# A change to a kernel

A Trainium2 kernel in raw Bass. Each change is traced through the code before it is run; then its result is given, and at the end why.

## The inputs

From the reference program:

~~~python
D_MODEL = 1024
BATCH = 1
SEQ = 256
DEPTH = 1
M_HEADS = 4
M_DQK = 128
M_DV = 128
M_CHUNK = 64
CONV_W = 4
F_HEADS = 8
F_DH = 64
Q_BLOCK = 128
N_EXPERTS = 32
TOP_K = 4
D_FF = D_MODEL
SWIGLU_ALPHA = 1.702
SWIGLU_LIMIT = 7.0
MOE_BLOCK = 256
DN_ALPHA = (2.0 * DEPTH) ** 0.25
DN_BETA = (8.0 * DEPTH) ** -0.25
LN_EPS = 1e-5
M_W = M_HEADS * M_DV
F_W = F_HEADS * F_DH
MQK_W = 2 * M_HEADS * M_DQK
MQK_OFF = 0
MV_OFF = MQK_OFF + MQK_W
MO_OFF = MV_OFF + M_W
MI_OFF = MO_OFF + M_W
MF_OFF = MI_OFF + M_HEADS
FQ_OFF = MF_OFF + M_HEADS
FK_OFF = FQ_OFF + F_W
FV_OFF = FK_OFF + F_W
FF_OFF = FV_OFF + F_W
GM_OFF = FF_OFF + F_HEADS
GF_OFF = GM_OFF + D_MODEL
IN_COLS = GF_OFF + D_MODEL
SPLIT_IDX = (MV_OFF, MO_OFF, MI_OFF, MF_OFF, FQ_OFF, FK_OFF, FV_OFF, FF_OFF, GM_OFF, GF_OFF)
kernel_name = "hybrid_mlstm_fox_moe_deepnorm"
_drawn_inputs = setup_inputs
def setup_inputs(seed: int = 0) -> dict:
    key = jax.random.key(seed)
    ks = jax.random.split(key, 20)
    L, D, E, F = DEPTH, D_MODEL, N_EXPERTS, D_FF
    def nrm(k, shape, scale):
        return jax.random.normal(k, shape, jnp.float32) * scale
    col_scale = np.ones((IN_COLS,), np.float32)
    col_scale[MV_OFF:MV_OFF + M_W] = DN_BETA
    col_scale[FV_OFF:FV_OFF + F_W] = DN_BETA
    b_off = np.zeros((IN_COLS,), np.float32)
    b_off[MF_OFF:MF_OFF + M_HEADS] = np.linspace(3.0, 6.0, M_HEADS)
    b_off[FF_OFF:FF_OFF + F_HEADS] = np.linspace(1.0, 5.0, F_HEADS)
    x = nrm(ks[0], (BATCH, SEQ, D), 1.0)
    w_in = nrm(ks[1], (L, D, IN_COLS), D ** -0.5) * jnp.asarray(col_scale)
    b_in = nrm(ks[2], (L, IN_COLS), 0.02) + jnp.asarray(b_off)
    m_conv_w = nrm(ks[3], (L, CONV_W, MQK_W), CONV_W ** -0.5)
    m_conv_b = nrm(ks[4], (L, MQK_W), 0.02)
    m_norm_g = 1.0 + nrm(ks[5], (L, M_W), 0.02)
    w_bm = nrm(ks[6], (L, M_W, D), DN_BETA * M_W ** -0.5)
    w_bf = nrm(ks[7], (L, F_W, D), DN_BETA * F_W ** -0.5)
    w_o = nrm(ks[8], (L, D, D), DN_BETA * D ** -0.5)
    ln1_g = 1.0 + nrm(ks[9], (L, D), 0.02)
    ln1_b = nrm(ks[10], (L, D), 0.02)
    w_router = nrm(ks[11], (L, D, E), D ** -0.5)
    b_router = nrm(ks[12], (L, E), 0.01)
    w_gu = nrm(ks[13], (L, E, D, 2 * F), DN_BETA * D ** -0.5)
    b_gu = nrm(ks[14], (L, E, 2 * F), 0.02)
    w_dn = nrm(ks[15], (L, E, F, D), DN_BETA * F ** -0.5)
    b_dn = nrm(ks[16], (L, E, D), 0.02)
    ln2_g = 1.0 + nrm(ks[17], (L, D), 0.02)
    ln2_b = nrm(ks[18], (L, D), 0.02)
    return {"x": x, "w_in": w_in, "b_in": b_in, "m_conv_w": m_conv_w, "m_conv_b": m_conv_b,
            "m_norm_g": m_norm_g, "w_bm": w_bm, "w_bf": w_bf, "w_o": w_o,
            "ln1_g": ln1_g, "ln1_b": ln1_b, "w_router": w_router, "b_router": b_router,
            "w_gu": w_gu, "b_gu": b_gu, "w_dn": w_dn, "b_dn": b_dn,
            "ln2_g": ln2_g, "ln2_b": ln2_b}
def setup_inputs(seed=0):
    import zlib
    import numpy as np
    out = dict(_drawn_inputs(seed))
    spreads = {}
    factors = {'m_conv_b': 8.0,
     'm_norm_g': 31.057,
     'b_router': 6.943,
     'b_gu': 8.0,
     'b_dn': 6.31,
     'ln2_g': 23.808,
     'ln2_b': 24.01,
     'w_bf': 3.361}
    for name, (base, spread) in spreads.items():
        noise = np.random.default_rng([zlib.crc32(name.encode()), seed]).standard_normal(out[name].shape)
        drawn = base * np.exp(spread * noise) if base else spread * noise
        out[name] = __import__('jax').numpy.asarray(drawn.astype(out[name].dtype))
    for name, factor in factors.items():
        out[name] = (out[name] * factor).astype(out[name].dtype)
    return out
~~~

## The kernel

This version passes the check below. Parts that the changes do not touch are left out, as marked.

~~~python
from contextlib import ExitStack
import concourse.bass as bass
# ... lines 3 to 8 stand in the diff
ACT = mybir.ActivationFunctionType
AX = mybir.AxisListType
P = 128
D = 1024
T = 256
TT = T // P
KC = D // P
M_HEADS, M_D = 4, 128
F_HEADS, F_D = 8, 64
# ... lines 18 to 27 left out
NEG = -1e30
# ... lines 29 to 42 stand in the diff
    ["N0", "V0"], ["B2", "V1"], ["N1", "V2"], ["B3", "V3"], ["N2"], ["N3"], [], [], [], [], [], [],
]
PARAM_ROWS = dict(mqk=0, mo=8, fq=12, fk=16, gm=20, gf=28, cw=36, cb=68, ng=76)
N_PARAM = 80
def build(nc, x, w_in, b_in, m_conv_w, m_conv_b, m_norm_g, w_bm, w_bf, w_o, ln1_g, ln1_b,
          w_router, b_router, w_gu, b_gu, w_dn, b_dn, ln2_g, ln2_b, out):
    with ExitStack() as ctx:
        def sb(name, shape, dt=F32):
            return ctx.enter_context(nc.sbuf_tensor(name, shape, dt))
# ... lines 52 to 68 stand in the diff
        maskT = sb("maskT", [P, P], BF16)
        maskS = sb("maskS", [P, P], BF16)
        identb = sb("identb", [P, P], BF16)
        ones_b = sb("ones_b", [P, P], BF16)
        below = sb("below", [P, P], BF16)
        upto3 = sb("upto3", [32, 3, 32], BF16)
        start64 = sb("start64", [32, 32], BF16)
# ... lines 76 to 88 stand in the diff
        fkz = fk_words.rearrange("p (b t) -> p b t", t=T)
        ln_g, ln_b = fk_words[:, 0:D], fk_words[:, D:2 * D]
        moe_at = at[0]
# ... lines 92 to 97 stand in the diff
        sel = take(F_HEADS * P).rearrange("p (h m) -> p h m", m=P)
# ... lines 99 to 109 stand in the diff
        param_raw = d_words[0:N_PARAM, 0:P]
        tmp_rows = d_words[0:64, 512:512 + 4 * T].rearrange("p (k t) -> p k t", t=T)
        hml_words = take(1024)
# ... lines 113 to 119 stand in the diff
        negmax = small[:, 0:32]
# ... lines 121 to 124 left out
        hrstd = small[:, 144:152]
# ... lines 126 to 129 left out
        colT = take(TT * 64).rearrange("p (a r) -> p a r", a=TT)
        em = take(8).rearrange("p (a h) -> p a h", a=TT)
        assert at[0] <= ARENA, at[0]
        at[0] = moe_at
# ... lines 134 to 143 left out
        at[0] = route_at
# ... lines 145 to 175 left out
        items_end = sb("items_end", [1, E], I32)
        last_item = sb("last_item", [1, E], I32)
        x_in = sem("x_in"); wg_in = sem("wg_in"); par_in = sem("par_in"); gb_in = sem("gb_in")
# ... lines 179 to 196 stand in the diff
        hf_sb = sem("hf_sb"); dec_sb = sem("dec_sb"); ptm_sb = sem("ptm_sb"); num_sb = sem("num_sb")
        hvar = sem("hvar"); hstd = sem("hstd"); hn_sb = sem("hn_sb"); gates_sig = sem("gates_sig"); hm_sb = sem("hm_sb")
        y_sb = sem("y_sb"); var1 = sem("var1"); std1 = sem("std1"); h1_sb = sem("h1_sb")
        hT_v = sem("hT_v"); hT_a = sem("hT_a"); lgmax = sem("lgmax"); gexp_sb = sem("gexp_sb")
        mask_sb = sem("mask_sb"); nb_sb = sem("nb_sb"); gpg_sb = sem("gpg_sb"); gpgT_sb = sem("gpgT_sb"); own_sb = sem("own_sb")
        tables = sem("tables")
        v_chain = sem("v_chain"); a_chain = sem("a_chain")
        pick_sb = sem("pick_sb"); gated_sb = sem("gated_sb"); selb_sb = sem("selb_sb")
        glu_sb = sem("glu_sb"); sig_sb = sem("sig_sb"); act_sb = sem("act_sb"); moe_v = sem("moe_v")
        xg_sb = sem("xg_sb"); actT_sb = sem("actT_sb"); gatedT_sb = sem("gatedT_sb"); ydn_sb = sem("ydn_sb")
        var2 = sem("var2"); std2 = sem("std2"); fin_sb = sem("fin_sb")
        def chunks(w):
            return w.rearrange("(c p) n -> p c n", p=P)
        def rows(v):
            return v.rearrange("(r p) -> r p", p=P)
        win = w_in[0]
        bin_ = b_in[0]
        block = ctx.enter_context(nc.Block())
        @block.sync
# ... lines 216 to 221 stand in the diff
                sp.dma_start(gbias[dst:dst + n, :], bin_[src:src + n].rearrange("(p a) -> p a", a=1)).then_inc(gb_in, 16)
            for name, src in (("mqk", bin_[MQK:MQK + 1024]), ("mo", bin_[MO:MO + 512]), ("fq", bin_[FQ:FQ + 1024]),
                              ("gm", bin_[GM:GM + 2048]), ("cw", m_conv_w[0].rearrange("j n -> (j n)")),
                              ("cb", m_conv_b[0]), ("ng", m_norm_g[0])):
# ... lines 226 to 243 stand in the diff
            for tt in range(TT):
                sp.dma_start(vm[:, tt, :, 0:M_D], bin_[MV:MV + 512].rearrange("(a h d) -> a h d", a=1, h=M_HEADS)
# ... lines 246 to 265 stand in the diff
                        w_gu[0][bass.ds(e, 1), k * P:(k + 1) * P, :].rearrange("a p n -> p (a n)")
                    sp.dma_start(slot[k], src).then_inc(slot_in[k], 16)
                else:
                    f0 = (k - GU_SLOTS) * 2 * P
# ... lines 270 to 280 stand in the diff
                for k in range(RING):
                    sp.wait_ge(released, last * RING + (k + 1))
                    load_slot(k, e)
            sp.wait_ge(h1_sb, 2 * TT)
            sp.dma_start(ln_g, ln2_g[0:1, :].to_broadcast([P, D])).then_inc(ln2_in, 16)
            sp.dma_start(ln_b, ln2_b[0:1, :].to_broadcast([P, D])).then_inc(ln2_in, 16)
            for tt in range(TT):
                sp.wait_ge(fin_sb, tt + 1)
# ... lines 289 to 293 left out
            def link(ins):
                count[0] += 1
                ins.then_inc(pool_chain, 1)
                pool.wait_ge(pool_chain, count[0])
# ... lines 298 to 353 left out
        def _(pe):
# ... lines 355 to 361 left out
            pe.wait_ge(consts, 1)
            pe.wait_ge(x_in, 16 * TT)
# ... lines 364 to 406 stand in the diff
                    pe.wait_ge(proj_sb, 12)
                    pe.wait_ge(rows_sb, 1)
                    pe.wait_ge(consts, 2)
                    pe.wait_ge(col_sb, 1)
# ... lines 411 to 453 left out
            def numerators(hd):
# ... lines 455 to 462 left out
                pe.matmul(o[:, T:T + M_D + 1], w[:, P:T], vm[:, 0, hd, :], start=True, stop=False)
                pe.matmul(o[:, T:T + M_D + 1], w[:, T:T + P], vm[:, 1, hd, :], start=False, stop=True).then_inc(N_ps, 1)
            kinds = {"S": scores, "T": turn, "V": values, "B": decay, "N": numerators}
# ... lines 466 to 504 stand in the diff
                for g in range(2):
# ... lines 506 to 609 left out
        def _(sc):
            count = [0]
            def link(ins):
# ... lines 613 to 631 stand in the diff
                if b >= 2:
# ... lines 633 to 643 stand in the diff
                sc.wait_ge(max_sb, u + 1)
                if u >= 2:
                    sc.wait_ge(T_ps, u - 1)
                for j in range(len(heads)):
                    last = sc.activation(pr[:, u % 2, j * n:(j + 1) * n], bank[2 + u % 2][:, j * n:(j + 1) * n], ACT.Exp,
                                         bias=negmax[:, 4 * u + j:4 * u + j + 1],
                                         accum_out=rsum[:, 4 * u + j:4 * u + j + 1])
                last.then_inc(exp_sb, 1)
            def decay_exp(hd):
                sc.wait_ge(B_ps, hd + 1)
                if hd >= 2:
                    sc.wait_ge(ptm_sb, hd - 1)
# ... lines 656 to 672 stand in the diff
            for tt in range(TT):
                sc.wait_ge(hT_ps, 2 * tt + 2)
                sc.copy(hT[:, 4:8, tt * P:(tt + 1) * P], bank[5 + 2 * tt][:, :].rearrange("p (c t) -> p c t", t=P)).then_inc(hT_a, 1)
            for tt in range(TT):
                sc.wait_ge(lgmax, tt + 1)
                sc.activation(gexp[:, tt, :], lg[:, tt, :], ACT.Exp, bias=ntop[:, tt:tt + 1]).then_inc(gexp_sb, 1)
# ... lines 679 to 684 left out
            with sc.Fori(0, n) as i:
# ... lines 686 to 691 left out
                sc.wait_ge(released, i * RING + RING)
                sc.copy(ydn, bank[2][:, :]).then_inc(ydn_sb, 1)
            sc.wait_ge(var2, 1)
            sc.activation(lrstd, lrstd, ACT.Sqrt).then_inc(std2, 1)
        @block.vector
        def _(v):
            count = [0]
            def link(ins):
# ... lines 700 to 726 stand in the diff
                    v.wait_ge(qk_sb, b - 1)
                cw = PARAM_ROWS["cw"]
                u, o = upad[:, b % 2, :], cv[:, b % 2, :]
# ... lines 730 to 737 left out
            def silu(b):
                v.wait_ge(csig, b + 1)
                v.scalar_tensor_tensor(out=qk[:, b, :], in0=cv[:, b % 2, :], scalar=1.0 if b < 4 else M_D ** -0.5,
# ... lines 741 to 770 stand in the diff
                v.wait_ge(S_ps, u + 1)
                link(v.tensor_reduce(negmax[:, 4 * u:4 * u + k],
                                     bank[2 + u % 2][:, :].rearrange("p (k n) -> p k n", k=k), AX.X, ALU.max))
                v.tensor_scalar(negmax[:, 4 * u:4 * u + k], negmax[:, 4 * u:4 * u + k], -1.0, None, ALU.mult).then_inc(max_sb, 1)
# ... lines 775 to 818 left out
            dest = [mo[:, b, :] for b in range(4)] + [gm[:, b, :] for b in range(8)] + [gf[:, b, :] for b in range(8)]
            pcol = [8 + b for b in range(4)] + [20 + b for b in range(8)] + [28 + b for b in range(8)]
# ... lines 821 to 828 stand in the diff
                if k == 15:
                    v.wait_ge(hstd, 1)
                    link(v.reciprocal(hrstd, hrstd))
                    for tt in range(TT):
                        for hd in range(M_HEADS):
                            j = tt * M_HEADS + hd
# ... lines 835 to 853 stand in the diff
# ... lines 854 to 856 left out
            for tt in range(TT):
                for j in range(2):
                    v.wait_ge(mix_ps, 2 * tt + j + 1)
# ... lines 860 to 993 left out
~~~

## The check

Each version is built for the chip and then run in the instruction-level simulator with its race detector on. The run must end, and the outputs must be finite and agree with the reference within bounds. A version can fail by a data race, a semaphore race, a deadlock, NaN or inf, wrong values, a read of memory that it has not written, or a refusal by the build. The simulator fills memory that was never written with NaN and refuses most reads of bytes that still belong to an earlier tile. The race detector takes semaphore waits and drains, with what follows from them, as order. Queue order serves between TensorE's matmuls and transposes, except in the row-tile case below; on another engine it does not order a compute instruction's write after an earlier compute instruction's read, whatever the distance. It also counts as data races, when nothing orders them, two engines on one PSUM bank and 32-partition quadrant, reads included; two matmuls from different row tiles of one tiling mode into one bank and quadrant; and two Pool instructions in which different Q7 cores both read or both write the same 16 partitions, the cores being counted from each operand's start partition. A wait on an engine's compute instruction covers its earlier compute instructions. Most reads of SBUF or PSUM bytes last written under another tensor's name are refused, padding included.

## Change 1, to the kernel above

~~~diff
--- before.py
+++ after.py
@@ -3,6 +3,7 @@
 from concourse import mybir
 F32 = mybir.dt.float32
 BF16 = mybir.dt.bfloat16
+F32R = mybir.dt.float32r
 I32 = mybir.dt.int32
 U32 = mybir.dt.uint32
 ALU = mybir.AluOpType
@@ -29,14 +30,30 @@
 MQK, MV, MO, MI, MF, FQ, FK, FV, FF, GM, GF = 0, 1024, 1536, 2048, 2052, 2056, 2568, 3080, 3592, 3600, 4624
 GROUPS = [MQK, MQK + 512, MV, FQ, FK, FV, MO, GM, GM + 512, GF, GF + 512]
 TOKEN_MAJOR = {2, 5}
-REGION = [0, 1, 2, 3, 4, 5, 0, 1, 2, 3, 0, 4, 5, 1, 2]
 W_BM, W_BF, W_O0, W_O1 = 11, 12, 13, 14
+RAW_REGIONS = 3
 REGIONS = 6
 RWORDS = KC * 512
 ARENA = 21660
 SLOT_WORDS = 2 * D_FF
 RING = 2 * REGIONS
 GU_SLOTS = KC
+SPLITS = 4
+TAIL = ["Y0", "Y1", "Y2", "O0", "Y3", "O1", "Y4", "O2", "Y5", "O3", "Y6", "Y7", "O4", "O5", "O6", "O7"]
+TAIL_AT = 4 * len(GROUPS)
+N_SPLIT = TAIL_AT + len(TAIL)
+BLOCK_UNIT, BLOCK_BANK = [], []
+for _g in range(len(GROUPS)):
+    if _g in TOKEN_MAJOR:
+        BLOCK_UNIT += [4 * _g + 3] * TT
+        BLOCK_BANK += [6, 7]
+    else:
+        BLOCK_UNIT += [4 * _g + q for q in range(4)]
+        BLOCK_BANK += [0, 1, 0, 1]
+def tail_unit(name):
+    return TAIL_AT + TAIL.index(name)
+def last_unit(n):
+    return 4 * n + 3 if n < 11 else tail_unit({W_BM: "Y7", W_BF: "Y7", W_O0: "O3", W_O1: "O7"}[n])
 UNITS = [(1, [2 * u, 2 * u + 1]) for u in range(4)] + [(0, [0, 1, 2, 3]), (0, [4, 5, 6, 7])]
 STEPS = [
     ["S0"], ["S1"], ["T0", "S2"], ["T1", "S3"], ["T2", "S4"], ["T3", "S5"], ["T4", "B0"], ["T5", "B1"],
@@ -52,17 +69,45 @@
         def sem(name):
             return ctx.enter_context(nc.semaphore(name))
         bank = [ctx.enter_context(nc.psum_tensor(f"bank{b}", [P, 512], F32)) for b in range(8)]
+        with ExitStack() as early:
+            early.enter_context(nc.sbuf_tensor("below_split", [P, RAW_REGIONS * RWORDS], F32))
+            split = early.enter_context(nc.sbuf_tensor("split", [P, (REGIONS - RAW_REGIONS) * RWORDS], F32R))
+            heads_split = early.enter_context(nc.sbuf_tensor("heads_split", [P, 5120], F32R))
         ring = sb("ring", [P, REGIONS * RWORDS])
+        arena = sb("arena", [P, ARENA])
+        at = [0]
+        def parts(words, n, t):
+            w = n * t
+            return [words[:, k * w:(k + 1) * w].rearrange("p (b t) -> p b t", t=t) for k in range(2)]
+        x_hi, x_lo = parts(split[:, 0:2 * KC * T], KC, T)
+        y_hi, y_lo = x_hi, x_lo
+        w_split = [split[:, 2 * KC * T + 2 * KC * P * k:2 * KC * T + 2 * KC * P * (k + 1)] for k in range(SPLITS)]
+        hm_hi, hm_lo = parts(heads_split[:, 0:2048], 4, T)
+        hf_hi, hf_lo = parts(heads_split[:, 3072:5120], 4, T)
         def region(n):
-            r = REGION[n]
-            return ring[:, r * RWORDS:(r + 1) * RWORDS]
-        wblk = [region(n).rearrange("p (c n) -> p c n", n=512) for n in range(11)]
-        wbm_sb = region(W_BM).rearrange("p (c n) -> p c n", n=D)
-        wbf_sb = region(W_BF).rearrange("p (c n) -> p c n", n=D)
-        wo_sb = [region(n).rearrange("p (c n) -> p c n", n=512) for n in (W_O0, W_O1)]
+            at_ = (n % RAW_REGIONS) * RWORDS
+            return ring[:, at_:at_ + RWORDS]
+        def raw_pieces(k):
+            if k < TAIL_AT:
+                g, q = k // 4, k % 4
+                w = region(g).rearrange("p (c n) -> p c n", n=512)
+                return g, [w[:, 2 * q:2 * q + 2, :] if g in TOKEN_MAJOR else w[:, :, q * P:(q + 1) * P]]
+            kind, f = TAIL[k - TAIL_AT][0], int(TAIL[k - TAIL_AT][1])
+            if kind == "Y":
+                return W_BF, [region(n).rearrange("p (c n) -> p c n", n=D)[:, :, f * P:(f + 1) * P] for n in (W_BM, W_BF)]
+            n = W_O0 + f // 4
+            return n, [region(n).rearrange("p (c n) -> p c n", n=D)[:, f % 4, :]]
+        def split_pieces(k, part):
+            w = w_split[k % SPLITS][:, part * KC * P:(part + 1) * KC * P]
+            if k < TAIL_AT and k // 4 in TOKEN_MAJOR:
+                return [w.rearrange("p (c n) -> p c n", n=512)]
+            if k < TAIL_AT:
+                return [w.rearrange("p (c n) -> p c n", n=P)]
+            if TAIL[k - TAIL_AT][0] == "Y":
+                return [w[:, b * 512:(b + 1) * 512].rearrange("p (c n) -> p c n", n=P) for b in range(2)]
+            return [w]
         slot = [ring[:, k * SLOT_WORDS:(k + 1) * SLOT_WORDS] for k in range(RING)]
         h = sb("h", [P, TT, D])
-        hT = sb("hT", [P, KC, T])
         bias3 = sb("bias3", [96, 3 * D], BF16)
         ident = sb("ident", [P, P])
         aident = sb("aident", [P, P])
@@ -76,13 +121,10 @@
         param = sb("param", [P, N_PARAM])
         gbias = sb("gbias", [P, 1])
         wr = sb("wr", [P, KC, E])
-        arena = sb("arena", [P, ARENA])
-        at = [0]
         def take(words):
             at[0] += words
             return arena[:, at[0] - words:at[0]]
         qk = take(2048).rearrange("p (b t) -> p b t", t=T)
-        hmT = qk[:, 0:4, :]
         fqT = take(1024).rearrange("p (b t) -> p b t", t=T)
         hfT = fqT
         fk_words = take(2048)
@@ -92,6 +134,8 @@
         gm = take(2048).rearrange("p (b t) -> p b t", t=T)
         gf = take(2048).rearrange("p (b t) -> p b t", t=T)
         mo = take(1024).rearrange("p (b t) -> p b t", t=T)
+        hmT = mo
+        hT = gf
         moe_end, route_at = at[0], at[0]
         vm = take(TT * M_HEADS * (M_D + 1)).rearrange("p (a h d) -> p a h d", a=TT, h=M_HEADS)
         fv = take(TT * 512).rearrange("p (a n) -> p a n", a=TT)
@@ -99,11 +143,11 @@
         route_end = at[0]
         pt_words = take(6 * 512)
         PT = pt_words.rearrange("p (u n) -> p u n", n=512)
-        yT = pt_words[:, 0:2048].rearrange("p (b t) -> p b t", t=T)
         bias_raw = pt_words[0:96, :]
         p_words = take(1024)
         pr = p_words.rearrange("p (b n) -> p b n", n=512)
         wg = p_words[:, 0:KC * 96].rearrange("p (c n) -> p c n", n=96)
+        ones256 = p_words[0:64, KC * 96:KC * 96 + T]
         d_words = take(4 * 384)
         dec = d_words[:, 0:768].rearrange("p (b n) -> p b n", n=384)
         ptm = d_words[:, 768:1536].rearrange("p (b n) -> p b n", n=384)
@@ -113,7 +157,6 @@
         hml = hml_words.rearrange("p (a h d) -> p a h d", a=TT, h=M_HEADS)
         cv = hml_words[:, 0:512].rearrange("p (b t) -> p b t", t=T)
         sg_c = hml_words[:, 512:1024].rearrange("p (b t) -> p b t", t=T)
-        ones256 = sg_c[0:64, 0, :]
         rowpack, rowM, rowF = take(T), take(T), take(T)
         upad = take(2 * (T + 4)).rearrange("p (b t) -> p b t", b=2)
         small = take(256)
@@ -179,18 +222,20 @@
         bias_in = sem("bias_in"); vb_in = sem("vb_in"); wr_in = sem("wr_in"); br_in = sem("br_in")
         ln1_in = sem("ln1_in"); ln2_in = sem("ln2_in")
         blk_in = [sem(f"blk_in{n}") for n in range(15)]
+        hi_sb = sem("hi_sb"); lo_sb = sem("lo_sb"); unit_used = sem("unit_used")
         slot_in = [sem(f"slot_in{k}") for k in range(RING)]
         out_done = sem("out_done")
         consts = sem("consts"); pool_chain = sem("pool_chain"); wg_zero = sem("wg_zero")
         bias3_done = sem("bias3_done"); iotas = sem("iotas")
         xT_ps = sem("xT_ps"); par_ps = sem("par_ps"); gate_ps = sem("gate_ps"); col_ps = sem("col_ps")
-        proj_ps = sem("proj_ps"); S_ps = sem("S_ps"); T_ps = sem("T_ps"); V_ps = sem("V_ps")
-        B_ps = sem("B_ps"); N_ps = sem("N_ps"); hm_ps = sem("hm_ps"); y_ps = sem("y_ps"); mix_ps = sem("mix_ps")
+        S_ps = sem("S_ps"); T_ps = sem("T_ps"); V_ps = sem("V_ps")
+        B_ps = sem("B_ps"); N_ps = sem("N_ps"); hm_ps = sem("hm_ps"); mix_ps = sem("mix_ps")
         hT_ps = sem("hT_ps"); lg_ps = sem("lg_ps"); cnt_ps = sem("cnt_ps"); end_ps = sem("end_ps")
         gpgT_ps = sem("gpgT_ps"); item_ps = sem("item_ps")
         released = sem("released")
         scat_ps = sem("scat_ps"); xg_ps = sem("xg_ps"); tr_ps = sem("tr_ps"); dn_ps = sem("dn_ps")
-        xT_v = sem("xT_v"); xT_a = sem("xT_a"); par_sb = sem("par_sb"); u_sb = sem("u_sb"); qk_sb = sem("qk_sb")
+        x_hi_sb = sem("x_hi_sb"); x_lo_sb = sem("x_lo_sb"); xT_a = sem("xT_a"); hf_hi_sb = sem("hf_hi_sb")
+        hf_lo_sb = sem("hf_lo_sb"); hm_hi_sb = sem("hm_hi_sb"); hm_lo_sb = sem("hm_lo_sb"); par_sb = sem("par_sb"); u_sb = sem("u_sb"); qk_sb = sem("qk_sb")
         proj_sb = sem("proj_sb"); logexp = sem("logexp"); z_sb = sem("z_sb"); rows_sb = sem("rows_sb")
         col_sb = sem("col_sb"); em_sb = sem("em_sb"); conv_sb = sem("conv_sb"); csig = sem("csig")
         max_sb = sem("max_sb"); exp_sb = sem("exp_sb"); prob_sb = sem("prob_sb"); PT_sb = sem("PT_sb")
@@ -216,6 +261,14 @@
         def _(sp):
             for tt in range(TT):
                 sp.dma_start(h[:, tt, :], x[0, tt * P:(tt + 1) * P, :]).then_inc(x_in, 16)
+            def load_block(n):
+                if n < 11:
+                    sp.dma_start(region(n).rearrange("p (c n) -> p c n", n=512),
+                                 chunks(win[:, GROUPS[n]:GROUPS[n] + 512])).then_inc(blk_in[n], 16)
+                else:
+                    src = {W_BM: w_bm[0], W_BF: w_bf[0], W_O0: w_o[0][0:512, :], W_O1: w_o[0][512:D, :]}[n]
+                    sp.dma_start(region(n).rearrange("p (c n) -> p c n", n=D), chunks(src)).then_inc(blk_in[n], 16)
+            load_block(0)
             sp.wait_ge(wg_zero, 1)
             for dst, src, n in ((0, MF, 4), (32, FF, 8), (64, MI, 4)):
                 sp.dma_start(wg[:, :, dst:dst + n], chunks(win[:, src:src + n])).then_inc(wg_in, 16)
@@ -226,18 +279,8 @@
                 r = PARAM_ROWS[name]
                 src = rows(src)
                 sp.dma_start(param_raw[r:r + src.shape[0], :], src).then_inc(par_in, 16)
-            def load_block(n):
-                if n < 11:
-                    sp.dma_start(wblk[n], chunks(win[:, GROUPS[n]:GROUPS[n] + 512])).then_inc(blk_in[n], 16)
-                elif n == W_BM:
-                    sp.dma_start(wbm_sb, chunks(w_bm[0])).then_inc(blk_in[n], 16)
-                elif n == W_BF:
-                    sp.dma_start(wbf_sb, chunks(w_bf[0])).then_inc(blk_in[n], 16)
-                else:
-                    j = n - W_O0
-                    sp.dma_start(wo_sb[j], chunks(w_o[0][:, j * 512:(j + 1) * 512])).then_inc(blk_in[n], 16)
-            for n in range(2):
-                load_block(n)
+            load_block(1)
+            load_block(2)
             for g in range(3):
                 sp.dma_start(bias_raw[32 * g:32 * g + 32, 0:2 * D], b_gu[0]).then_inc(bias_in, 16)
                 sp.dma_start(bias_raw[32 * g:32 * g + 32, 2 * D:3 * D], b_dn[0]).then_inc(bias_in, 16)
@@ -246,20 +289,16 @@
                              .to_broadcast([P, M_HEADS, M_D])).then_inc(vb_in, 16)
                 sp.dma_start(fv[:, tt, :], bin_[FV:FV + 512].rearrange("(a n) -> a n", a=1)
                              .to_broadcast([P, 512])).then_inc(vb_in, 16)
-            for n in range(2, 6):
+            sp.dma_start(wr[:, :, :], chunks(w_router[0])).then_inc(wr_in, 16)
+            def load_when_split(n):
+                sp.wait_ge(lo_sb, last_unit(n - RAW_REGIONS) + 1)
                 load_block(n)
-            sp.dma_start(wr[:, :, :], chunks(w_router[0])).then_inc(wr_in, 16)
-            done_after = {0: 4, 1: 8, 2: 10, 3: 14, 4: 18, 5: 20, 6: 24, 7: 28, 8: 32, 9: 36, 10: 40}
-            for n in (6, 7, 8, 9, W_BM, W_BF, 10, W_O0, W_O1):
-                before = max(m for m in range(n) if REGION[m] == REGION[n])
-                sp.wait_ge(proj_ps, done_after[before])
-                load_block(n)
-            sp.wait_ge(S_ps, len(UNITS))
-            sp.dma_start(ln_g, ln1_g[0:1, :].to_broadcast([P, D])).then_inc(ln1_in, 16)
-            sp.dma_start(ln_b, ln1_b[0:1, :].to_broadcast([P, D])).then_inc(ln1_in, 16)
+            for n in range(3, W_O1):
+                load_when_split(n)
             sp.wait_ge(N_ps, M_HEADS)
             sp.wait_ge(V_ps, 4)
             sp.dma_start(br, b_router[0:1, :].to_broadcast([P, E])).then_inc(br_in, 16)
+            load_when_split(W_O1)
             def load_slot(k, e):
                 if k < GU_SLOTS:
                     src = w_gu[0, e, k * P:(k + 1) * P, :] if isinstance(e, int) else \
@@ -270,11 +309,19 @@
                     src = chunks(w_dn[0, e, f0:f0 + 2 * P, :]) if isinstance(e, int) else \
                         w_dn[0][bass.ds(e, 1), f0:f0 + 2 * P, :].rearrange("a (c p) n -> p (a c) n", p=P)
                     sp.dma_start(slot[k].rearrange("p (c n) -> p c n", n=D), src).then_inc(slot_in[k], 16)
-            for slots, signal, value in (((6, 7), proj_ps, 36), ((0, 1), proj_ps, 40), ((8, 9, 10, 11), y_ps, KC),
-                                         ((2, 3, 4, 5), mix_ps, 4)):
-                sp.wait_ge(signal, value)
-                for k in slots:
+            for n in (W_BF, W_O0):
+                sp.wait_ge(lo_sb, last_unit(n) + 1)
+                for k in range(2 * (n % RAW_REGIONS), 2 * (n % RAW_REGIONS) + 2):
                     load_slot(k, 0)
+            sp.wait_ge(unit_used, tail_unit("Y7") + 1)
+            sp.dma_start(ln_g, ln1_g[0:1, :].to_broadcast([P, D])).then_inc(ln1_in, 16)
+            sp.dma_start(ln_b, ln1_b[0:1, :].to_broadcast([P, D])).then_inc(ln1_in, 16)
+            sp.wait_ge(lo_sb, N_SPLIT)
+            for k in (4, 5):
+                load_slot(k, 0)
+            sp.wait_ge(mix_ps, 2 * TT)
+            for k in range(2 * RAW_REGIONS, RING):
+                load_slot(k, 0)
             sp.wait_ge(tables, 1)
             with sp.Fori(1, E) as e:
                 last = sp.value_load(last_item[0:1, bass.ds(e - 1, 1)], min_val=0, max_val=MAX_ITEMS - 1)
@@ -364,43 +411,52 @@
             transposes(h, [4, 5, 6, 7], xT_ps)
             pe.wait_ge(par_in, 16 * 7)
             pe.transpose(bank[3][:, 0:N_PARAM], param_raw, ident[0:N_PARAM, 0:N_PARAM]).then_inc(par_ps, 1)
+            def product(out, stationary, moving, start, stop):
+                (s_hi, s_lo), (m_hi, m_lo) = stationary, moving
+                pe.matmul(out, s_hi, m_hi, start=start, stop=False)
+                pe.matmul(out, s_hi, m_lo, start=False, stop=False)
+                return pe.matmul(out, s_lo, m_hi, start=False, stop=stop)
+            state = {"unit": 0}
+            def project(g, q):
+                k = state["unit"]
+                state["unit"] += 1
+                pe.wait_ge(lo_sb, k + 1)
+                w = [split_pieces(k, part)[0] for part in range(2)]
+                if g in TOKEN_MAJOR:
+                    if q == 0 and g > min(TOKEN_MAJOR):
+                        pe.wait_ge(proj_sb, 2)
+                    for tt in range(TT):
+                        for c in range(2):
+                            f = 2 * q + c
+                            last = product(bank[6 + tt][:, :], [x[:, f, tt * P:(tt + 1) * P] for x in (x_hi, x_lo)],
+                                           [p[:, c, :] for p in w], f == 0, f == KC - 1)
+                else:
+                    n = BLOCK_UNIT.index(k)
+                    before = [m for m in range(n) if BLOCK_BANK[m] == BLOCK_BANK[n]]
+                    if before and before[-1] < 8:
+                        pe.wait_ge(u_sb, before[-1] + 1)
+                    elif before:
+                        pe.wait_ge(proj_sb, before[-1] - 7)
+                    for c in range(KC):
+                        last = product(bank[BLOCK_BANK[n]][:, 0:T], [p[:, c, :] for p in w],
+                                       (x_hi[:, c, :], x_lo[:, c, :]), c == 0, c == KC - 1)
+                last.then_inc(unit_used, 1)
+            pe.wait_ge(x_lo_sb, 4)
+            project(0, 0)
+            project(0, 1)
             pe.wait_ge(wg_in, 48)
-            pe.wait_ge(xT_v, 2)
-            pe.wait_ge(xT_a, 2)
+            pe.wait_ge(xT_a, 4)
             for c in range(KC):
                 last = pe.matmul(bank[2][0:96, 0:T], wg[:, c, :], hT[:, c, :], start=(c == 0), stop=(c == KC - 1))
             last.then_inc(gate_ps, 1)
-            state = {"block": 0}
-            def free_bank(n):
-                m = n - 2
-                if 0 <= m < 8:
-                    pe.wait_ge(u_sb, m + 1)
-                elif m >= 8:
-                    pe.wait_ge(proj_sb, m - 7)
-            def project(g, b):
-                n = state["block"]
-                if b == 0:
-                    pe.wait_ge(blk_in[g], 16)
-                free_bank(n)
-                for c in range(KC):
-                    if g in TOKEN_MAJOR:
-                        last = pe.matmul(bank[n % 2][:, :], hT[:, c, b * P:(b + 1) * P], wblk[g][:, c, :],
-                                         start=(c == 0), stop=(c == KC - 1))
-                    else:
-                        last = pe.matmul(bank[n % 2][:, 0:T], wblk[g][:, c, b * P:(b + 1) * P], hT[:, c, :],
-                                         start=(c == 0), stop=(c == KC - 1))
-                last.then_inc(proj_ps, 1)
-                state["block"] += 1
-            for b in range(4):
-                project(0, b)
-            pe.wait_ge(rows_sb, 1)
-            pe.wait_ge(par_sb, 1)
-            for tt in range(TT):
-                last = pe.transpose(bank[3][:, tt * P:(tt + 1) * P], rowpack[:, tt * P:(tt + 1) * P], ident[:, :])
-            last.then_inc(col_ps, 1)
-            for g in range(1, 6):
-                for b in range(2 if g in TOKEN_MAJOR else 4):
-                    project(g, b)
+            for k in range(2, 24):
+                project(k // 4, k % 4)
+                if k == 8:
+                    pe.wait_ge(rows_sb, 1)
+                    pe.wait_ge(par_sb, 1)
+                    for tt in range(TT):
+                        last = pe.transpose(bank[3][:, tt * P:(tt + 1) * P], rowpack[:, tt * P:(tt + 1) * P], ident[:, :])
+                    last.then_inc(col_ps, 1)
             def scores(u):
                 tt, heads = UNITS[u]
                 if u == 0:
@@ -466,39 +522,53 @@
             for k, steps in enumerate(STEPS):
                 for s in steps:
                     kinds[s[0]](int(s[1]))
+                if k == 18:
+                    pe.wait_ge(hn_sb, 1)
+                    for b in range(2):
+                        for j in range(2):
+                            for tt in range(TT):
+                                last = pe.transpose(bank[2 + b][:, (j * TT + tt) * P:(j * TT + tt + 1) * P],
+                                                    hml[:, tt, 2 * b + j, :], ident[:, :])
+                        last.then_inc(hm_ps, 1)
                 project(6 + k // 4, k % 4)
-            pe.wait_ge(hn_sb, 1)
-            for b in range(2):
-                for j in range(2):
-                    for tt in range(TT):
-                        last = pe.transpose(bank[2 + b][:, (j * TT + tt) * P:(j * TT + tt + 1) * P],
-                                            hml[:, tt, 2 * b + j, :], ident[:, :])
-                last.then_inc(hm_ps, 1)
-            for f in range(KC):
+            def branches(f):
+                k = tail_unit(f"Y{f}")
                 if f == 0:
-                    pe.wait_ge(hm_sb, 4)
-                    pe.wait_ge(hf_sb, 4)
+                    pe.wait_ge(hm_lo_sb, 2)
+                    pe.wait_ge(hf_lo_sb, 1)
                     pe.wait_ge(num_sb, 4)
-                    pe.wait_ge(blk_in[W_BM], 16)
-                    pe.wait_ge(blk_in[W_BF], 16)
                 if f >= 2:
                     pe.wait_ge(y_sb, f - 1)
-                for c in range(4):
-                    pe.matmul(bank[4 + f % 2][:, 0:T], wbm_sb[:, c, f * P:(f + 1) * P], hmT[:, c, :],
-                              start=(c == 0), stop=(c == 3))
-                for c in range(4):
-                    last = pe.matmul(bank[6 + f % 2][:, 0:T], wbf_sb[:, c, f * P:(f + 1) * P], hfT[:, c, :],
-                                     start=(c == 0), stop=(c == 3))
-                last.then_inc(y_ps, 1)
+                pe.wait_ge(lo_sb, k + 1)
+                for b, (hi, lo) in enumerate(((hm_hi, hm_lo), (hf_hi, hf_lo))):
+                    w = [split_pieces(k, part)[b] for part in range(2)]
+                    for c in range(4):
+                        last = product(bank[4 + 2 * b + f % 2][:, 0:T], [p[:, c, :] for p in w], (hi[:, c, :], lo[:, c, :]),
+                                       c == 0, c == 3)
+                last.then_inc(unit_used, 1)
+            def mix(c, tt, j):
+                w = [split_pieces(tail_unit(f"O{c}"), part)[0][:, j * 512:(j + 1) * 512] for part in range(2)]
+                return product(bank[2 * tt + j][:, :], [y[:, c, tt * P:(tt + 1) * P] for y in (y_hi, y_lo)], w,
+                               c == 0, c == KC - 1)
+            def mix_both(c):
+                if c == 0:
+                    pe.wait_ge(proj_sb, 32)
+                    pe.wait_ge(hm_sb, 2)
+                pe.wait_ge(lo_sb, tail_unit(f"O{c}") + 1)
+                pe.wait_ge(y_sb, c + 1)
+                for tt in range(TT):
+                    for j in range(2):
+                        last = mix(c, tt, j)
+                last.then_inc(unit_used, 1)
+            for name in TAIL[:-SPLITS]:
+                (branches if name[0] == "Y" else mix_both)(int(name[1]))
             for tt in range(TT):
                 for j in range(2):
-                    if tt == 0:
-                        pe.wait_ge(blk_in[W_O0 + j], 16)
-                    for c in range(KC):
+                    for c in range(KC - SPLITS, KC):
                         if tt == 0 and j == 0:
+                            pe.wait_ge(lo_sb, tail_unit(f"O{c}") + 1)
                             pe.wait_ge(y_sb, c + 1)
-                        last = pe.matmul(bank[2 * tt + j][:, :], yT[:, c, tt * P:(tt + 1) * P], wo_sb[j][:, c, :],
-                                         start=(c == 0), stop=(c == KC - 1))
+                        last = mix(c, tt, j)
                     last.then_inc(mix_ps, 1)
             pe.wait_ge(wr_in, 16)
             for tt in range(TT):
@@ -613,19 +683,34 @@
                 count[0] += 1
                 ins.then_inc(a_chain, 1)
                 sc.wait_ge(a_chain, count[0])
-            for g in (2, 3):
+            def split_high(k):
+                n, pieces = raw_pieces(k)
+                if k in (0, TAIL_AT) or raw_pieces(k - 1)[0] != n:
+                    sc.wait_ge(blk_in[n], 16)
+                    if n == W_BF:
+                        sc.wait_ge(blk_in[W_BM], 16)
+                if k >= SPLITS:
+                    sc.wait_ge(unit_used, k - SPLITS + 1)
+                for src, dst in zip(pieces, split_pieces(k, 0)):
+                    last = sc.copy(dst, src)
+                last.then_inc(hi_sb, 1)
+            for g in range(4):
                 sc.wait_ge(xT_ps, g + 1)
+                sc.copy(x_hi[:, 2 * g:2 * g + 2, :], bank[4 + g][:, :].rearrange("p (c t) -> p c t", t=T)).then_inc(x_hi_sb, 1)
+            for k in range(2):
+                split_high(k)
+            for g in range(4):
+                sc.wait_ge(x_lo_sb, g + 1)
                 sc.copy(hT[:, 2 * g:2 * g + 2, :], bank[4 + g][:, :].rearrange("p (c t) -> p c t", t=T)).then_inc(xT_a, 1)
-            sc.wait_ge(z_sb, 1)
-            link(sc.activation(tmp_rows[:, 2, :], tmp_rows[:, 1, :], ACT.Exp))
-            sc.activation(tmp_rows[:, 1, :], tmp_rows[:, 2, :], ACT.Ln, bias=1.0).then_inc(logexp, 1)
+            for k in range(2, SPLITS):
+                split_high(k)
             def conv_sigmoid(b):
                 sc.wait_ge(conv_sb, b + 1)
                 if b >= 2:
                     sc.wait_ge(qk_sb, b - 1)
                 sc.activation(sg_c[:, b % 2, :], cv[:, b % 2, :], ACT.Sigmoid).then_inc(csig, 1)
             for b in range(8):
-                sc.wait_ge(proj_ps, b + 1)
+                sc.wait_ge(unit_used, b + 1)
                 if b == 0:
                     sc.wait_ge(par_sb, 1)
                     sc.wait_ge(consts, 2)
@@ -633,11 +718,19 @@
                     sc.wait_ge(conv_sb, b - 1)
                 sc.activation(upad[:, b % 2, 3:3 + T], bank[b % 2][:, 0:T], ACT.Identity,
                               bias=param[:, b:b + 1]).then_inc(u_sb, 1)
+                split_high(b + SPLITS)
                 if b >= 1:
                     conv_sigmoid(b - 1)
+                if b == 2:
+                    sc.wait_ge(z_sb, 1)
+                    link(sc.activation(tmp_rows[:, 2, :], tmp_rows[:, 1, :], ACT.Exp))
+                    sc.activation(tmp_rows[:, 1, :], tmp_rows[:, 2, :], ACT.Ln, bias=1.0).then_inc(logexp, 1)
             conv_sigmoid(7)
-            sc.wait_ge(col_sb, 1)
-            sc.activation(em, colT[:, :, 32:36], ACT.Exp).then_inc(em_sb, 1)
+            for k in range(8, 24):
+                split_high(k + SPLITS)
+                if k == 12:
+                    sc.wait_ge(col_sb, 1)
+                    sc.activation(em, colT[:, :, 32:36], ACT.Exp).then_inc(em_sb, 1)
             def softmax_exp(u):
                 tt, heads = UNITS[u]
                 n = (tt + 1) * P
@@ -656,17 +749,36 @@
                 for s, (o, n) in enumerate(((0, T), (T, P))):
                     sc.activation(dec[:, hd % 2, o:o + n], bank[2][:, o:o + n], ACT.Exp,
                                   bias=colT[:, s, hd:hd + 1]).then_inc(dec_sb, 1)
-            for steps in STEPS:
+            def open_gate(g, blocks):
+                sc.wait_ge(proj_sb, blocks)
+                sc.activation(g, g, ACT.Sigmoid).then_inc(gates_sig, 1)
+            for k, steps in enumerate(STEPS):
                 for s in steps:
                     if s[0] == "S":
                         softmax_exp(int(s[1]))
                     if s[0] == "B":
                         decay_exp(int(s[1]))
-            sc.wait_ge(hvar, 1)
-            sc.activation(hrstd, hrstd, ACT.Sqrt).then_inc(hstd, 1)
-            for g, blocks in ((mo, 16), (gm, 24), (gf[:, 0:4, :], 28), (gf[:, 4:8, :], 32)):
-                sc.wait_ge(proj_sb, blocks)
-                sc.activation(g, g, ACT.Sigmoid).then_inc(gates_sig, 1)
+                split_high(24 + k + SPLITS)
+                if k == 12:
+                    open_gate(mo, 16)
+                if k == 13:
+                    open_gate(gm[:, 0:4, :], 24)
+                if k == 14:
+                    sc.wait_ge(hf_sb, 4)
+                    sc.copy(hf_hi, hfT).then_inc(hf_hi_sb, 1)
+                if k == 15:
+                    sc.wait_ge(hvar, 1)
+                    sc.activation(hrstd, hrstd, ACT.Sqrt).then_inc(hstd, 1)
+                if k == 16:
+                    open_gate(gm[:, 4:8, :], 24)
+                if k == 17:
+                    open_gate(gf[:, 0:4, :], 28)
+            for b in range(2):
+                sc.wait_ge(hm_sb, b + 1)
+                sc.copy(hm_hi[:, 2 * b:2 * b + 2, :], hmT[:, 2 * b:2 * b + 2, :]).then_inc(hm_hi_sb, 1)
+            open_gate(gf[:, 4:8, :], 32)
+            for k in range(TAIL_AT + SPLITS, N_SPLIT):
+                split_high(k)
             for tt in range(TT):
                 sc.wait_ge(var1, tt + 1)
                 sc.activation(lrstd[:, tt:tt + 1], lrstd[:, tt:tt + 1], ACT.Sqrt).then_inc(std1, 1)
@@ -700,27 +812,37 @@
                 count[0] += 1
                 ins.then_inc(v_chain, 1)
                 v.wait_ge(v_chain, count[0])
-            for g in (0, 1):
-                v.wait_ge(xT_ps, g + 1)
-                v.tensor_copy(hT[:, 2 * g:2 * g + 2, :], bank[4 + g][:, :].rearrange("p (c t) -> p c t", t=T)).then_inc(xT_v, 1)
+            def split_low(k):
+                v.wait_ge(hi_sb, k + 1)
+                for src, hi, lo in zip(raw_pieces(k)[1], split_pieces(k, 0), split_pieces(k, 1)):
+                    last = v.tensor_tensor(lo, src, hi.bitcast(F32), ALU.subtract)
+                last.then_inc(lo_sb, 1)
+            for g in range(4):
+                v.wait_ge(x_hi_sb, g + 1)
+                v.tensor_tensor(x_lo[:, 2 * g:2 * g + 2, :], bank[4 + g][:, :].rearrange("p (c t) -> p c t", t=T),
+                                x_hi[:, 2 * g:2 * g + 2, :].bitcast(F32), ALU.subtract).then_inc(x_lo_sb, 1)
             v.wait_ge(par_ps, 1)
             v.tensor_copy(param[:, :], bank[3][:, 0:N_PARAM]).then_inc(par_sb, 1)
-            v.wait_ge(gate_ps, 1)
-            v.wait_ge(gb_in, 48)
+            for k in range(SPLITS):
+                split_low(k)
             z, ln1p, logf, gate_in = (tmp_rows[:, k, :] for k in range(4))
-            link(v.tensor_scalar(z, bank[2][0:64, 0:T], gbias[0:64, :], None, ALU.add))
-            v.scalar_tensor_tensor(out=ln1p, in0=z, scalar=-1.0, in1=z, op0=ALU.mult, op1=ALU.min).then_inc(z_sb, 1)
-            v.tensor_scalar(gate_in[0:4, :], bank[2][64:68, 0:T], gbias[64:68, :], None, ALU.add)
-            v.wait_ge(logexp, 1)
-            link(v.scalar_tensor_tensor(out=logf, in0=z, scalar=0.0, in1=ln1p, op0=ALU.min, op1=ALU.subtract))
-            v.wait_ge(consts, 2)
-            link(v.tensor_tensor_scan(z, ones256, logf, 0.0, ALU.mult, ALU.add))
-            link(v.tensor_tensor(rowpack[0:4, :], gate_in[0:4, :], z[0:4, :], ALU.subtract))
-            link(v.tensor_tensor_scan(ln1p[0:4, :], rowpack[0:4, :], rowpack[0:4, :], 0.0, ALU.max, ALU.max))
-            v.tensor_scalar(rowM[0:4, :], ln1p[0:4, :], -1.0, None, ALU.mult)
-            v.scalar_tensor_tensor(out=rowpack[32:36, :], in0=z[0:4, :], scalar=-1.0, in1=ln1p[0:4, :],
-                                   op0=ALU.mult, op1=ALU.subtract)
-            v.tensor_scalar(rowF[0:8, :], z[32:40, :], -1.0, None, ALU.mult).then_inc(rows_sb, 1)
+            def gate_inputs():
+                v.wait_ge(gate_ps, 1)
+                v.wait_ge(gb_in, 48)
+                link(v.tensor_scalar(z, bank[2][0:64, 0:T], gbias[0:64, :], None, ALU.add))
+                v.scalar_tensor_tensor(out=ln1p, in0=z, scalar=-1.0, in1=z, op0=ALU.mult, op1=ALU.min).then_inc(z_sb, 1)
+                v.tensor_scalar(gate_in[0:4, :], bank[2][64:68, 0:T], gbias[64:68, :], None, ALU.add)
+            def gate_rows():
+                v.wait_ge(logexp, 1)
+                link(v.scalar_tensor_tensor(out=logf, in0=z, scalar=0.0, in1=ln1p, op0=ALU.min, op1=ALU.subtract))
+                v.wait_ge(consts, 2)
+                link(v.tensor_tensor_scan(z, ones256, logf, 0.0, ALU.mult, ALU.add))
+                link(v.tensor_tensor(rowpack[0:4, :], gate_in[0:4, :], z[0:4, :], ALU.subtract))
+                link(v.tensor_tensor_scan(ln1p[0:4, :], rowpack[0:4, :], rowpack[0:4, :], 0.0, ALU.max, ALU.max))
+                v.tensor_scalar(rowM[0:4, :], ln1p[0:4, :], -1.0, None, ALU.mult)
+                v.scalar_tensor_tensor(out=rowpack[32:36, :], in0=z[0:4, :], scalar=-1.0, in1=ln1p[0:4, :],
+                                       op0=ALU.mult, op1=ALU.subtract)
+                v.tensor_scalar(rowF[0:8, :], z[32:40, :], -1.0, None, ALU.mult).then_inc(rows_sb, 1)
             def conv(b):
                 v.wait_ge(u_sb, b + 1)
                 if b >= 2:
@@ -741,30 +863,37 @@
                                        in1=sg_c[:, b % 2, :], op0=ALU.mult, op1=ALU.mult).then_inc(qk_sb, 1)
             for b in range(8):
                 conv(b)
-                if b == 4:
-                    v.wait_ge(col_ps, 1)
-                    v.tensor_copy(colT, bank[3][:, 0:TT * P].rearrange("p (a r) -> p a r", a=TT)[:, :, 0:64]).then_inc(col_sb, 1)
+                split_low(b + SPLITS)
+                if b == 1:
+                    gate_inputs()
+                if b == 3:
+                    gate_rows()
                 if b >= 1:
                     silu(b - 1)
             silu(7)
-            v.wait_ge(vb_in, 64)
-            for tt in range(TT):
-                v.wait_ge(proj_ps, 9 + tt)
-                v.tensor_tensor(vm[:, tt, :, 0:M_D], bank[tt % 2][:, :].rearrange("p (h d) -> p h d", h=M_HEADS),
-                                vm[:, tt, :, 0:M_D], ALU.add).then_inc(proj_sb, 1)
-            for b in range(4):
-                v.wait_ge(proj_ps, 11 + b)
-                v.tensor_scalar(fqT[:, b, :], bank[b % 2][:, 0:T], param[:, 12 + b:13 + b], F_D ** -0.5,
-                                ALU.add, ALU.mult).then_inc(proj_sb, 1)
-            for b in range(4):
-                v.wait_ge(proj_ps, 15 + b)
-                for j in range(2):
-                    r = slice(64 * j, 64 * j + 64)
-                    last = v.tensor_scalar(fkz[r, 2 * b + j, :], bank[b % 2][r, 0:T], param[r, 16 + b:17 + b], None, ALU.add)
-                last.then_inc(proj_sb, 1)
-            for tt in range(TT):
-                v.wait_ge(proj_ps, 19 + tt)
-                v.tensor_tensor(fv[:, tt, :], bank[tt % 2][:, :], fv[:, tt, :], ALU.add).then_inc(proj_sb, 1)
+            for k in range(8, 24):
+                v.wait_ge(unit_used, k + 1)
+                split_low(k + SPLITS)
+                if k == 9:
+                    v.wait_ge(col_ps, 1)
+                    v.tensor_copy(colT, bank[3][:, 0:TT * P].rearrange("p (a r) -> p a r", a=TT)[:, :, 0:64]).then_inc(col_sb, 1)
+                b = k % 4
+                if k == 11:
+                    v.wait_ge(vb_in, 64)
+                    for tt in range(TT):
+                        v.tensor_tensor(vm[:, tt, :, 0:M_D], bank[6 + tt][:, :].rearrange("p (h d) -> p h d", h=M_HEADS),
+                                        vm[:, tt, :, 0:M_D], ALU.add).then_inc(proj_sb, 1)
+                elif 12 <= k < 16:
+                    v.tensor_scalar(fqT[:, b, :], bank[b % 2][:, 0:T], param[:, 12 + b:13 + b], F_D ** -0.5,
+                                    ALU.add, ALU.mult).then_inc(proj_sb, 1)
+                elif 16 <= k < 20:
+                    for j in range(2):
+                        r = slice(64 * j, 64 * j + 64)
+                        last = v.tensor_scalar(fkz[r, 2 * b + j, :], bank[b % 2][r, 0:T], param[r, 16 + b:17 + b], None, ALU.add)
+                    last.then_inc(proj_sb, 1)
+                elif k == 23:
+                    for tt in range(TT):
+                        v.tensor_tensor(fv[:, tt, :], bank[6 + tt][:, :], fv[:, tt, :], ALU.add).then_inc(proj_sb, 1)
             def row_max(u):
                 tt, heads = UNITS[u]
                 k = len(heads)
@@ -821,8 +950,9 @@
             for k, steps in enumerate(STEPS):
                 for s in after.get(k, []) + [s for s in steps if s[0] != "B"]:
                     kinds[s[0]](int(s[1]))
-                v.wait_ge(proj_ps, 21 + k)
+                v.wait_ge(unit_used, 24 + k + 1)
                 v.tensor_scalar(dest[k], bank[k % 2][:, 0:T], param[:, pcol[k]:pcol[k] + 1], None, ALU.add).then_inc(proj_sb, 1)
+                split_low(24 + k + SPLITS)
                 if k == 13:
                     v.wait_ge(proj_sb, 26)
                     v.tensor_scalar(hrstd, hstat.rearrange("p (k s) -> p k s", s=2)[:, :, 1], LN_EPS, None, ALU.add).then_inc(hvar, 1)
@@ -835,19 +965,36 @@
                             last = v.tensor_scalar(hml[:, tt, hd, :], hml[:, tt, hd, :], hstat[:, 2 * j:2 * j + 1],
                                                    hrstd[:, j:j + 1], ALU.subtract, ALU.mult)
                     last.then_inc(hn_sb, 1)
-            v.wait_ge(gates_sig, 1)
-            for hd in range(M_HEADS):
-                v.wait_ge(hm_ps, hd // 2 + 1)
-                ng = PARAM_ROWS["ng"] + hd
-                v.scalar_tensor_tensor(out=hmT[:, hd, :], in0=bank[2 + hd // 2][:, (hd % 2) * T:(hd % 2 + 1) * T],
-                                       scalar=param[:, ng:ng + 1], in1=mo[:, hd, :], op0=ALU.mult, op1=ALU.mult).then_inc(hm_sb, 1)
-            yt = upad.rearrange("p b t -> p (b t)")[:, 0:2 * T].rearrange("p (b t) -> p b t", t=T)
-            for f in range(KC):
-                v.wait_ge(y_ps, f + 1)
-                v.wait_ge(gates_sig, 3 + f // 4)
-                v.tensor_tensor(yT[:, f, :], bank[4 + f % 2][:, 0:T], gm[:, f, :], ALU.mult)
-                link(v.tensor_tensor(yt[:, f % 2, :], bank[6 + f % 2][:, 0:T], gf[:, f, :], ALU.mult))
-                v.tensor_tensor(yT[:, f, :], yT[:, f, :], yt[:, f % 2, :], ALU.add).then_inc(y_sb, 1)
+                if k == 16:
+                    v.wait_ge(hf_hi_sb, 1)
+                    v.tensor_tensor(hf_lo, hfT, hf_hi.bitcast(F32), ALU.subtract).then_inc(hf_lo_sb, 1)
+                if k == 18:
+                    v.wait_ge(gates_sig, 1)
+                    for b in range(2):
+                        v.wait_ge(hm_ps, b + 1)
+                        for hd in (2 * b, 2 * b + 1):
+                            ng = PARAM_ROWS["ng"] + hd
+                            last = v.scalar_tensor_tensor(out=hmT[:, hd, :], in0=bank[2 + b][:, (hd % 2) * T:(hd % 2 + 1) * T],
+                                                          scalar=param[:, ng:ng + 1], in1=mo[:, hd, :],
+                                                          op0=ALU.mult, op1=ALU.mult)
+                        last.then_inc(hm_sb, 1)
+            def merge(f):
+                v.wait_ge(unit_used, tail_unit(f"Y{f}") + 1)
+                v.wait_ge(gates_sig, 5 if f >= 4 else 4)
+                v.tensor_tensor(gm[:, f, :], bank[4 + f % 2][:, 0:T], gm[:, f, :], ALU.mult)
+                link(v.tensor_tensor(gf[:, f, :], bank[6 + f % 2][:, 0:T], gf[:, f, :], ALU.mult))
+                link(v.tensor_tensor(gm[:, f, :], gm[:, f, :], gf[:, f, :], ALU.add))
+                link(v.tensor_copy(y_hi[:, f, :], gm[:, f, :]))
+                v.tensor_tensor(y_lo[:, f, :], gm[:, f, :], y_hi[:, f, :].bitcast(F32), ALU.subtract).then_inc(y_sb, 1)
+            for b in range(2):
+                v.wait_ge(hm_hi_sb, b + 1)
+                v.tensor_tensor(hm_lo[:, 2 * b:2 * b + 2, :], hmT[:, 2 * b:2 * b + 2, :],
+                                hm_hi[:, 2 * b:2 * b + 2, :].bitcast(F32), ALU.subtract).then_inc(hm_lo_sb, 1)
+            for t, name in enumerate(TAIL):
+                if name[0] == "Y":
+                    merge(int(name[1]))
+                if t + SPLITS < len(TAIL):
+                    split_low(TAIL_AT + t + SPLITS)
             def statistics(src, tt):
                 for j in range(2):
                     last = v.bn_stats(bn6[:, 12 * tt + 6 * j:12 * tt + 6 * j + 6], src(j))
~~~

### Trace

1. Inventory, in diff order.
   - F32R is added. Raw weights go to three ring regions, with SPLITS=4 hi/lo buffers and a TAIL order Y0..Y7/O0..O7.
   - `below_split`, `split` and `heads_split` are allocated early and freed, so `ring` and `arena` overlay them. `hT` becomes `gf`, `hmT` becomes `mo`, and `ones256` moves into `p_words`.
   - `hi_sb`, `lo_sb`, `unit_used` and the x/hf/hm hi/lo semaphores are added; `proj_ps` and `y_ps` go.
   - SP reloads on `lo_sb`. PE uses three-matmul products with token-major groups in banks 6 and 7. ACT makes the highs except `y_hi`, and DVE makes the lows and `y_hi`. The gate work is interleaved, and `hm` is transposed at k=18.

2. Overlay sizes. `below_split` is 3·4096=12288 words and `split` is 12288, together `ring`'s 24576. Inside `split`, x_hi/x_lo take 4096 and four buffers of 2048 take 8192, which totals 12288. `heads_split` (5120) covers `qk` (0:2048), `fqT` (2048:3072) and `fk_words` (3072:5120). hm_hi/lo use 0:2048 and hf_hi/lo use 3072:5120, so `fqT`, still read as `hfT`, is untouched. Raw regions use ring words 0:12288 only. Are any of these bytes read under the wrong name? `fk_words` is next written by the `ln_g`/`ln_b` DMAs and slots 6..11 by `load_slot`, each before its later arena or ring read.

3. Counts. TAIL_AT=44 and N_SPLIT=60. Units 0..23 come before STEPS and 24..43 within its 20 steps. Units 44..55 increment `unit_used`, giving 56. The largest need is `split_high(59)`, which waits 59-4+1=56, so skipping the increment for O4..O7 is enough.

4. Start. ACT fills x_hi from banks 4..7, DVE subtracts after `x_hi_sb`, and ACT copies `hT` after `x_lo_sb`. ACT and DVE therefore never share a bank there. PE starts unit 0 on `x_lo_sb` 4 and `lo_sb` 1. ACT issues highs 0 and 1 before `hT`, so units 0 and 1 can run. The gate matmul follows on `xT_a` 4, after which highs 2 and 3 are ready. Can the gate path cycle? DVE at b=1 needs `hi_sb` 6, which ACT gives at b=1 before `conv_sigmoid(0)`, and then `gate_ps`. ACT waits `z_sb` only at b=2, after `split_high(6)`. DVE at b=2 needs `hi_sb` 7, already issued. At b=3 `split_low(7)` needs `hi_sb` 8, which ACT gives at b=3, past the Exp/Ln pair. `gate_rows` then finds `logexp`. PE's `rows_sb` wait follows unit 8, whose low (8) DVE makes at b=4, after `gate_rows`. No cycle.

5. Buffer reuse. High 4 writes buffer 0 after `unit_used` 1, and PE's unit 0 had waited `lo_sb` 1, so DVE's reads of that high are covered. Low 4 waits `hi_sb` 5, inheriting the PE release. Middle trip, k=12 of STEPS: ACT `split_high(40)` waits `unit_used` 37 (unit 36, that step's project), and DVE waits `unit_used` 37 before `split_low(40)`. The same chain holds at unit 51, which reuses O0's buffer after 48.

6. Raw regions. Load 3 waits `lo_sb` 4, load 11 waits 36, load 12 waits 40 and load 13 waits 44. W_O1 (region 2, over W_BM) waits `tail_unit("Y7")+1`=56. Does that stall the tail? `split_low(55)` runs at t=7 (O2), and highs 56..59 come later, so the load can be issued. DVE reads raw bytes after `hi_sb`, behind ACT's `blk_in` wait; Y units wait for both W_BM and W_BF. Each `blk_in` semaphore has a single DMA, so no partial counts mix.

7. PSUM for projections. Unit 8 writes bank 6 without a wait of its own: is the x transpose still being read? PE waited `xT_a` 4 before the gate matmul, and ACT's copies wait for DVE's reads. Group 5 waits `proj_sb` 2. For banks 0/1, unit 12 is block 10, waiting `u_sb` 7; block 12 waits `proj_sb` 3; block 20 waits 9 (vm 2, fq 4, third fk block). These match DVE's order. In `product`, only the first term of the first chunk carries `start`. That agrees with the Trainium skill on PSUM: the first matmul clears the bits of the bank and the rest accumulate.

8. ACT in STEPS now stalls on `unit_used`. At k=14 `hf_sb` 4 follows V3 at step 11. At k=15 ACT issues high 43 before waiting `hvar`, which DVE sent at k=13; DVE's low 43 then its `hstd` wait are served. At k=18 PE waits `hn_sb` from k=15, transposes into banks 2/3 and runs unit 42. DVE takes `unit_used` 43 and then `hm_ps`. The bodies of `turn`, `values` and `decay` are left out; the printed order gives PE the exponentials from earlier steps.

9. Tail. `hm_lo_sb` 2 follows ACT's `hm_hi`, which follows `hm_sb`, so Y0 can start. ACT reaches `split_high(48)` only after opening the last gate. `merge(0)` waits `unit_used` 45 and `gates_sig` 4 (mo, gm halves, first gf half), and f≥4 waits 5. Its in-place writes are joined by `link`, which also covers the first gm product. It overwrites x_hi chunk 0 after Y0, hence after all projections. Y2 waits `y_sb` 1 for bank 4/6 reuse. O0 writes banks 0..3 after `proj_sb` 32 and `hm_sb` 2.

10. Final mix. The last four O units keep all four buffers until each bank finishes. DVE's first residual read is on its own finished bank. Slots 0..3 load after W_BF and W_O0 are split, slots 4,5 after `lo_sb` 60, and 6..11 after `mix_ps` 4. `ln_g` lands after Y7, when hf_hi/lo are read out.

11. Aliases. `hT` in `gf`: the gate matmul precedes `unit_used` 37, after which DVE first writes `gf`. After the mix, `hT` is rewritten once the merges are done. MoE tiles taken at `moe_at` also overlay `gf`; most of their writes are left out. `ones256` occupies columns 768:1024, beside `wg`'s 768; its writer is left out, but DVE's `consts` 2 wait stands, and `pr` is overwritten only after `max_sb`.

12. Operand rules. The lows read at most one PSUM input, the matmul operands are both F32R, and outputs are ≤512 columns. High plus low keeps precision close to fp32, dropping only lo·lo. Views of arena replace the old ones, so the ARENA sum is unchanged, and the 2048-word `hT` disappears.

13. Weighing. No printed line leads to a failure. The riskiest access is merge's y_hi over x_hi, closed by `v.wait_ge(unit_used, tail_unit(f"Y{f}") + 1)`. The remaining doubt is in the unseen MoE tiles over `gf` and F32R handling at build. The forecast is a pass.

Verdict before the run: it passes the check (chance of passing: 80 in 100).

### Result

The version passed the check.

## Why change 1 passed

A near version failed with a data race:

~~~text
PsumBankConflict: PSUM bank conflict (core 0): Activation READ(bank4) and the earlier DVE READ(bank4) both use PSUM bank 4, partitions 0-31, and nothing orders them: the earlier instruction is DVE instruction #1 and engine Activation is only synchronized with DVE instructions through #0.
Prior Instruction I-2451 : DVE TensorTensor wait:S[x_hi_sb]>=1 out=[dt.float32r@split_set+2048:[[12288, 128], [1, 512]]] in=[dt.float32@bank4_set:[[512, 128], [1, 512]], dt.float32@split_set:[[12288, 128], [1, 512]]] op=AluOpType.subtract  update:S[x_lo_sb]++1
[cut]
~~~

From that version to this one:

~~~diff
--- before.py
+++ after.py
@@ -148,4 +148,5 @@
         pr = p_words.rearrange("p (b n) -> p b n", n=512)
         wg = p_words[:, 0:KC * 96].rearrange("p (c n) -> p c n", n=96)
+        ones256 = p_words[0:64, KC * 96:KC * 96 + T]
         d_words = take(4 * 384)
         dec = d_words[:, 0:768].rearrange("p (b n) -> p b n", n=384)
@@ -157,5 +158,4 @@
         cv = hml_words[:, 0:512].rearrange("p (b t) -> p b t", t=T)
         sg_c = hml_words[:, 512:1024].rearrange("p (b t) -> p b t", t=T)
-        ones256 = sg_c[0:64, 0, :]
         rowpack, rowM, rowF = take(T), take(T), take(T)
         upad = take(2 * (T + 4)).rearrange("p (b t) -> p b t", b=2)
@@ -701,4 +701,5 @@
                 split_high(k)
             for g in range(4):
+                sc.wait_ge(x_lo_sb, g + 1)
                 sc.copy(hT[:, 2 * g:2 * g + 2, :], bank[4 + g][:, :].rearrange("p (c t) -> p c t", t=T)).then_inc(xT_a, 1)
             for k in range(2, SPLITS):
@@ -954,4 +955,5 @@
                 split_low(24 + k + SPLITS)
                 if k == 13:
+                    v.wait_ge(proj_sb, 26)
                     v.tensor_scalar(hrstd, hstat.rearrange("p (k s) -> p k s", s=2)[:, :, 1], LN_EPS, None, ALU.add).then_inc(hvar, 1)
                 if k == 15:
@@ -979,5 +981,5 @@
             def merge(f):
                 v.wait_ge(unit_used, tail_unit(f"Y{f}") + 1)
-                v.wait_ge(gates_sig, (2, 3, 4, 5)[2 * (f // 4) + 1] if f >= 4 else 4)
+                v.wait_ge(gates_sig, 5 if f >= 4 else 4)
                 v.tensor_tensor(gm[:, f, :], bank[4 + f % 2][:, 0:T], gm[:, f, :], ALU.mult)
                 link(v.tensor_tensor(gf[:, f, :], bank[6 + f % 2][:, 0:T], gf[:, f, :], ALU.mult))
~~~

The weakest place is the start, where each of banks 4 to 7 is read three times by two engines. ScalarE copies the bank into `x_hi`, VectorE subtracts to make `x_lo`, then ScalarE copies the bank again into `hT`. `v.wait_ge(x_hi_sb, g + 1)` orders the first two reads. The second and third are ordered only by `sc.wait_ge(x_lo_sb, g + 1)` before `sc.copy(hT[...], bank[4 + g]...)`.

The near version lacked that wait. Between ScalarE's two loops of copies stood only `split_high(0)` and `split_high(1)`, of which the first waits on `blk_in` and neither on anything from VectorE, since k is below `SPLITS`. Its message names exactly this pair: an Activation read of bank4 and I-2451, the subtract that waits `x_hi_sb` ≥ 1 and raises `x_lo_sb`. Activation was synchronized with DVE only through #0, and the subtract is #1.

Two reads conflict by the check's rule. The Trainium skill on PSUM says the same of the chip: ScalarE-read against VectorE-read on one bank and quadrant raised `PSUM_COLLISION`. The chip was not run here.

The wait closes no cycle: the subtracts need only `x_hi_sb`, which ScalarE has already raised. PE then waits `xT_a` 4 before the gate matmul, so unit 8 finds bank 6 free of readers.

The trace in hindsight. The forecast was right. Step 4 decided it: it puts the `hT` copy "after `x_lo_sb`" and concludes that the engines do not share a bank there, the pair the near run reported. Step 7 carries that order on to bank 6. Recounted: 56 `unit_used` increments, `split_high(59)` waits 56, `split_high(40)` waits 37, W_O1 waits `lo_sb` 56, block 20 waits `proj_sb` 9; all hold. Step 13 ranks the `y_hi` overwrite as the riskiest access, though the near run failed at bank 4. The pass settles, for the simulator, step 13's doubts about the MoE tiles over `gf` and F32R at the build. Steps 8, 10 and 11 rested partly on left-out lines.

To carry over. When a PSUM bank gains a second reader on another engine, check that each later read waits for the other engine's read as well as for the write, because two reads of one bank and quadrant collide too.
